# Transformer block: local attention, convolution branch, router and sixteen gated experts

A Trainium2 kernel in Tile, and a series of changes to it. Each change is traced through the code, then its result is given.

The kernel projects a normalised input into q, k, v and a gated convolution branch, splitting operands into a rounded high part and a low residual so that `mm3` can recover precision. An attention loop of 128 tiles then runs `scores`, `transposes` and `values` at staggered steps, with convolution statistics and `w_out` splitting hung beside it through `on`. A second loop over 16 token blocks combines both branches, stores the residual and the normalised rows, and computes router affinities and ranks before the experts run. Large tiles share the 22 `s` slots of `big`, medium ones the eight `e2` slots of `sm`, columns four slots per tag of `tiny`, and matmul results eight PSUM banks. Tile supplies the semaphores and releases a slot once every access of its tile is done, and loads issued through `load` carry an extra dependency on the latest TensorE instruction.

## The inputs

The reference program's inputs, by name, type and shape:

~~~text
x: float32 [1, 2048, 1024]
norm1_g: float32 [1, 1024]
w_in: float32 [1, 1024, 2560]
rpb: float32 [1, 8, 15, 31]
conv_w: float32 [1, 31, 512]
conv_b: float32 [1, 512]
conv_ln_g: float32 [1, 512]
conv_ln_b: float32 [1, 512]
attn_out_g: float32 [1, 512]
conv_out_g: float32 [1, 512]
w_out: float32 [1, 1024, 1024]
norm2_g: float32 [1, 1024]
w_router: float32 [1, 1024, 16]
w_gate: float32 [1, 16, 1024, 2048]
w_up: float32 [1, 16, 1024, 2048]
w_down: float32 [1, 16, 2048, 1024]
final_g: float32 [1024]
~~~

## The kernel

This version passes the check below. Parts that the changes do not touch are left out, as marked.

~~~python
from contextlib import ExitStack
import concourse.bass as bass
import concourse.tile as tile
from concourse import mybir
from concourse.masks import make_identity
from concourse._compat import with_exitstack
F32 = mybir.dt.float32
F32R = mybir.dt.float32r
BF16 = mybir.dt.bfloat16
I32 = mybir.dt.int32
AF = mybir.ActivationFunctionType
ALU = mybir.AluOpType
AX = mybir.AxisListType
P = 128
T = 2048
D = 1024
H = 8
E = 16
FF = 2048
CAP = 256
EPS = 1e-6
NEG = -1.0e30
BIG = 1024.0
EULER = 2.718281828459045
N_SLOTS = 22
NORM_POOL = 2
POOL_LO = 1
LAG = 9
RG = [(0, 0, 12), (1, 4, 16), (1, 12, 16), (2, 20, 12)]
RV_ROWS = [12, 16, 12]
CB = [(0, 0, 24), (1, 8, 32), (1, 24, 32), (2, 40, 24)]
CV_COLS = [24, 32, 24]
CBO = [0, 3, 1, 2]
TB_OFF = [0, 1920, 960]
TB_W = 3200
PV_G1, PV_CW, PV_CB, PV_OG = 0, 8, 132, 136
PV_N = 144
C_ONES, C_TRI, C_IOTA, C_BASE, C_AUX = 0, 128, 256, 512, 528
C_N = 528 + 32
# ... lines 40 to 56 left out
):
    nc = tc.nc
    ctx.enter_context(tc.manual_schedule())
    const = ctx.enter_context(tc.tile_pool(name="const", bufs=1))
    dram = ctx.enter_context(tc.tile_pool(name="dram", bufs=1, space=bass.MemoryType.DRAM))
    psum = ctx.enter_context(tc.tile_pool(name="psum", bufs=8, space=bass.MemoryType.PSUM))
    tiny = ctx.enter_context(tc.tile_pool(name="tiny", bufs=4))
    sm = ctx.enter_context(tc.tile_pool(name="sm", bufs=8))
    big = ctx.enter_context(tc.tile_pool(name="big", bufs=N_SLOTS))
    counter = [0]
    def uid(s):
        counter[0] += 1
        return f"{s}{counter[0]}"
    def slot(shape, dt=F32):
        return big.tile(shape, dt, tag="s", name=uid("s"))
    def e2(shape, dt=F32):
        return sm.tile(shape, dt, tag="e2", name=uid("e"))
    def col(n=1, dt=F32, tag="c"):
        return tiny.tile([P, n], dt, tag=f"{tag}{n}", name=uid("c"))
    def bank(shape, dt=F32):
        return psum.tile(shape, dt, tag="b", name=uid("b"))
    pe = [None]
    def mm(o, l, r, start, stop):
        pe[0] = nc.tensor.matmul(o, l, r, start=start, stop=stop)
    def tr(o, i, idt):
        pe[0] = nc.tensor.transpose(o, i, idt)
    def load(dst, src):
        i = nc.sync.dma_start(dst, src)
        tc.add_manual_dep(
            i.ins, pe[0].ins.name, mybir.DependencyInfo(mybir.DependencyClass.Sync, mybir.DependencyReason.DATA),
            reason="load order",
        )
    def mm3(o, lh, ll, rh, rl, start, stop):
        mm(o, lh, rh, start, False)
        mm(o, lh, rl, False, False)
        mm(o, ll, rh, False, stop)
    def split(hi, lo, src):
        nc.scalar.activation(hi, src, AF.Copy)
        nc.vector.tensor_tensor(lo, src, hi.bitcast(F32), op=ALU.subtract)
    ident = const.tile([P, P], F32, name="ident")
    make_identity(nc, ident)
    pv_sb = const.tile([P, PV_N], F32, tag="pv", name="pv_sb")
    nc.sync.dma_start(pv_sb, pv)
    nhalf = const.tile([P, 8], F32, name="nhalf")
    nc.gpsimd.memset(nhalf, -0.5)
    one = const.tile([P, 1], F32, name="one")
    nc.gpsimd.memset(one, 1.0)
    euler = const.tile([P, E], F32, name="euler")
    nc.gpsimd.memset(euler, EULER)
    def rsqrt_mean(ss, n, k=1, r=None):
        a = col(k)
        nc.vector.tensor_scalar(a, ss, 1.0 / n, EPS, op0=ALU.mult, op1=ALU.add)
        if r is None:
            r = col(k)
        nc.gpsimd.tensor_tensor(out=r, in0=a, in1=nhalf[:, :k], op=ALU.pow)
        return r
    qh_scr = dram.tile([H * 64, T], F32R, name="qh_scr")
    ql_scr = dram.tile([H * 64, T], F32R, name="ql_scr")
    kh_scr = dram.tile([H * 64, T], F32R, name="kh_scr")
    kl_scr = dram.tile([H * 64, T], F32R, name="kl_scr")
    v_scr = dram.tile([H, 4, 64, 8, P], F32R, name="v_scr")
    dw_scr = dram.tile([4, P, 4, 512], F32, name="dw_scr")
    y_scr = dram.tile([4, P, 4, 512], F32, name="y_scr")
    acc = dram.tile([T, D], F32, name="acc")
    h2_scr = dram.tile([T, D], F32, name="h2_scr")
    hT = []
    def load_xT(c):
        ts_ = []
        for dh in range(2):
            t = slot([P, 4, 512])
            nc.sync.dma_start(
                t, xT[dh * 512 : (dh + 1) * 512, c * 512 : (c + 1) * 512].rearrange("(a p) t -> p a t", p=P)
            )
            ts_.append(t)
        return ts_
    def load_x(c):
        ts_ = []
        for hf in range(2):
            t = slot([P, 2, D])
            r0 = c * 512 + hf * 256
            nc.sync.dma_start(t, x[r0 : r0 + 256, :].rearrange("(a p) d -> p a d", p=P))
            ts_.append(t)
        return ts_
    def norm_scale(xs):
        ms = col(4, tag="ms")
        for j in range(4):
            t = xs[j // 2][:, j % 2, :]
            nc.scalar.activation(t, t, AF.Square, accum_out=ms[:, j : j + 1])
        return rsqrt_mean(ms, D, 4)
    def spread(r):
        rb = bank([P, 512])
        for j in range(4):
            tr(rb[:, j * P : (j + 1) * P], r[:, j : j + 1].to_broadcast([P, P]), ident)
        return rb
    def norm_apply(c, xt, rb):
        parts = [(slot([P, 4, 512], F32R), slot([P, 4, 512], F32R)) for _ in xt]
        def rest(k):
            dh, bs = k // 2, slice(2 * (k % 2), 2 * (k % 2) + 2)
            hi, lo = parts[dh]
            eng = nc.gpsimd if k == POOL_LO and c else nc.vector
            eng.tensor_tensor(out=lo[:, bs], in0=xt[dh][:, bs], in1=hi[:, bs].bitcast(F32), op=ALU.subtract)
        for k in range(4):
# ... lines 159 to 169 left out
    def load_w(*cols):
        raw = const.tile([P, 8, 256], F32, tag="ab", name=uid("raw"))
        n = 256 // len(cols)
        for s, f0 in enumerate(cols):
            nc.sync.dma_start(
                raw[:, :, s * n : (s + 1) * n], w_in[:, f0 : f0 + n].rearrange("(d p) f -> p d f", p=P)
            )
        return raw
    def split_w(raw, s, eng=None):
        w = slot([P, 2, 8, P], F32R)
        v = raw[:, :, s * P : (s + 1) * P]
        nc.scalar.activation(w[:, 0], v, AF.Copy)
        (eng or nc.gpsimd).tensor_tensor(out=w[:, 1], in0=v, in1=w[:, 0].bitcast(F32), op=ALU.subtract)
        return w
    def proj(ps, w, c, permute=False):
        for d in range(8):
            rh, rl = hT[c][d // 4][0][:, d % 4, :], hT[c][d // 4][1][:, d % 4, :]
            if permute:
                rh = rh.rearrange("p (r b c) -> p b r c", r=8, b=4)
                rl = rl.rearrange("p (r b c) -> p b r c", r=8, b=4)
            mm3(ps, w[:, 0, d, :], w[:, 1, d, :], rh, rl, d == 0, d == 7)
    fill, later = [], []
    now, credit = [0], [0.0]
    def pump(t):
        now[0] += t
        credit[0] += t
        while fill and credit[0] >= fill[0][0]:
            cost, f = fill.pop(0)
            credit[0] -= cost
            f()
        if not fill:
            credit[0] = 0.0
        while later and later[0][0] <= now[0]:
            later.pop(0)[1]()
    def conv_block(i, u):
        a = slot([P, T])
        tap_w = lambda k: pv_sb[:, PV_CW + i * 31 + k : PV_CW + i * 31 + k + 1]
        def first():
            nc.vector.tensor_scalar(
                a, u, tap_w(15), pv_sb[:, PV_CB + i : PV_CB + i + 1], op0=ALU.mult, op1=ALU.add
            )
        def tap(k):
            sh = k - 15
            s, e = max(0, -sh), T - max(0, sh)
            nc.vector.scalar_tensor_tensor(
                a[:, s:e], u[:, s + sh : e + sh], tap_w(k), a[:, s:e], op0=ALU.mult, op1=ALU.add
            )
        def to_tokens(b):
            ps = bank([P, 4, P])
            for j in range(4):
                tr(ps[:, j, :], a[:, (b * 4 + j) * P : (b * 4 + j + 1) * P], ident)
            st = e2([P, 4, P])
            nc.scalar.activation(st, ps, AF.Copy)
            nc.scalar.dma_start(dw_scr[b, :, :, i * P : (i + 1) * P], st)
        def finish():
            for b in range(4):
                later.append((now[0] + LAG + 4 * b, lambda b=b: to_tokens(b)))
        return [(1.3, first)] + [(2.3, lambda k=k: tap(k)) for k in range(31) if k != 15] + [(0, finish)]
    def a_or_g(w, c):
        ps = bank([P, 512])
        proj(ps, w, c)
        return ps
    def gate_a(i, u, wa, wg, c, between=None):
        pg = a_or_g(wg, c)
        sg = e2([P, 512])
        nc.scalar.activation(sg, pg, AF.Sigmoid)
        if between:
            between()
        pa = a_or_g(wa, c)
        nc.vector.tensor_tensor(u[:, c * 512 : (c + 1) * 512], pa, sg, op=ALU.mult)
    def q_part(b, w, c):
        ps = bank([P, 512])
        proj(ps, w, c, permute=True)
        hi, lo = e2([P, 512], F32R), e2([P, 512], F32R)
        nc.scalar.activation(hi, ps, AF.Copy, scale=0.125)
        nc.vector.scalar_tensor_tensor(lo, ps, 0.125, hi.bitcast(F32), op0=ALU.mult, op1=ALU.subtract)
        cs = slice(c * 512, (c + 1) * 512)
        nc.sync.dma_start(qh_scr[b * P : (b + 1) * P, cs].bitcast(F32), hi.bitcast(F32))
        nc.sync.dma_start(ql_scr[b * P : (b + 1) * P, cs].bitcast(F32), lo.bitcast(F32))
    def k_part(b, w, c):
        ps = bank([P, 512])
        proj(ps, w, c)
        hi, lo = e2([P, 512], F32R), e2([P, 512], F32R)
        split(hi, lo, ps)
        cs = slice(c * 512, (c + 1) * 512)
        nc.sync.dma_start(kh_scr[b * P : (b + 1) * P, cs].bitcast(F32), hi.bitcast(F32))
        nc.sync.dma_start(kl_scr[b * P : (b + 1) * P, cs].bitcast(F32), lo.bitcast(F32))
    def v_part(hh, wh, wl, t):
        c, j = divmod(t, 4)
        ps = bank([P, 256])
        for d in range(8):
            lh = hT[c][d // 4][0][:, d % 4, j * P : (j + 1) * P]
            ll = hT[c][d // 4][1][:, d % 4, j * P : (j + 1) * P]
            mm3(ps, lh, ll, wh[:, d, :], wl[:, d, :], d == 0, d == 7)
        st = e2([P, 4, P], F32R)
        parts = st.rearrange("p (a b) (k d) -> p a (b k) d", b=2, k=2)
        split(parts[:, :, 0::3], parts[:, :, 1:3], ps.rearrange("p (a b d) -> p a b d", a=2, b=2))
        r0 = 2 * (t % 2)
        nc.scalar.dma_start(
            v_scr[hh * 4 : (hh + 1) * 4, r0 : r0 + 2, :, t // 2, :].rearrange("h r c d -> (r c) h d").bitcast(F32),
            st.bitcast(F32),
        )
    heads = {}
    tbs, vts = {}, {}
    def load_qk(h):
        qt = slot([P, T], F32R)
        hs = slice(h * 64, (h + 1) * 64)
        for scr, o in ((qh_scr, (h % 2) * 64), (ql_scr, (1 - h % 2) * 64)):
            load(qt[o : o + 64].bitcast(F32), scr[hs].bitcast(F32))
        kh = slot([P, T], F32R)
        load(kh.bitcast(F32), kh_scr[hs].bitcast(F32).unsqueeze(0).to_broadcast([2, 64, T]))
        heads[h] = [qt, kh, None]
    def load_kl(h):
        kl = slot([P, T], F32R)
        load(kl.bitcast(F32), kl_scr[h * 64 : (h + 1) * 64].bitcast(F32).unsqueeze(0).to_broadcast([2, 64, T]))
        heads[h][2] = kl
    def load_v(h, k):
        vt = slot([P, 2, 8, P], F32R)
        for j, cb in enumerate(CBO[2 * k : 2 * k + 2]):
            _, c0, ncol = CB[cb]
            load(vt[: 4 * ncol, j].bitcast(F32), v_scr[h, :, c0 : c0 + ncol].bitcast(F32))
            vts[h, cb] = vt[:, j]
    def load_tb(h, k):
        o, w = ((0, TB_OFF[1]), (TB_OFF[1], TB_W - TB_OFF[1]))[k]
        t = slot([P, w])
        load(t, tb[h, :, o : o + w])
        tbs[h, k] = t
    jobs = [("q", 1), ("a", 1), ("q", 2), ("q", 3), ("a", 2), ("k", 0), ("k", 1), ("a", 3), ("k", 2), ("k", 3), ("v", 0), ("v", 1)]
    ws, raws = {}, {}
    def fetch(n):
        kind, i = jobs[n]
        if kind == "a":
            raws[n] = load_w(2048 + i * P, 1536 + i * P)
        elif kind == "v":
            raws[n] = load_w(1024 + i * 256)
        elif i % 2 == 0:
            raws[n] = raws[n + 1] = load_w(512 * (kind == "k") + i * P)
    def prepare(n):
        kind, i = jobs[n]
        raw = raws.pop(n)
        if kind == "v":
            wh, wl = slot([P, 8, 256], F32R), slot([P, 8, 256], F32R)
            nc.scalar.activation(wh, raw, AF.Copy)
            nc.gpsimd.tensor_tensor(out=wl, in0=raw, in1=wh.bitcast(F32), op=ALU.subtract)
            ws[n] = (wh, wl)
        elif kind == "a":
            ws[n] = [split_w(raw, 0), split_w(raw, 1)]
        else:
            ws[n] = [split_w(raw, i % 2)]
    xs, xts = {}, {}
# ... lines 320 to 343 left out
    fill += conv_block(0, u)
    for n, (kind, i) in enumerate(jobs):
        if n + 1 < len(jobs):
            fetch(n + 1)
        w = ws.pop(n)
        if kind == "a":
            u = slot([P, T])
        for c in range(4):
# ... lines 352 to 356 left out
            elif kind == "v":
# ... lines 358 to 362 left out
                if i == 1:
# ... lines 364 to 366 left out
                    elif c == 1:
                        load_tb(0, 0)
                        load_tb(0, 1)
                        load_v(0, 0)
            else:
                (q_part if kind == "q" else k_part)(i, w[0], c)
                pump(4.4)
        if kind == "a":
            fill += conv_block(i, u)
    attn = [slot([P, T]) for _ in range(4)]
    ys, ymv, wo = {}, {}, {}
    def conv_load(c):
        ys[c] = slot([P, 4, 512])
        ymv[c] = col(8, tag="mv")
        load(ys[c], dw_scr[c])
    def conv_stats(c, t):
        bst = col(6, tag="bs")
        nc.vector.bn_stats(bst, ys[c][:, t])
        nc.vector.bn_aggr(ymv[c][:, 2 * t : 2 * t + 2], bst)
    def conv_rstd(c):
        ymv[c, "r"] = rsqrt_mean(ymv[c].rearrange("p (r k) -> p r k", k=2)[:, :, 1], 1.0, 4)
    def conv_norm(c, t):
        y = ys[c][:, t]
        nc.vector.tensor_scalar(
            y, y, ymv[c][:, 2 * t : 2 * t + 1], ymv[c, "r"][:, t : t + 1], op0=ALU.subtract, op1=ALU.mult
        )
        nc.gpsimd.tensor_tensor(out=y, in0=y, in1=ln_gb[:, 0], op=ALU.mult)
        nc.gpsimd.tensor_tensor(out=y, in0=y, in1=ln_gb[:, 1], op=ALU.add)
    def conv_store(c):
        nc.gpsimd.dma_start(y_scr[c], ys[c])
    def wo_load(b):
        raw = slot([P, 2, D])
        load(raw, w_out[b * 256 : (b + 1) * 256, :].rearrange("(e p) f -> p e f", p=P))
        wo[b] = [None, None, raw]
    def wo_lead(b, s, k):
        if wo[b][0] is None:
            wo[b][0:2] = slot([P, 2, D], F32R), slot([P, 2, D], F32R)
        hi, lo, raw = (v[:, s, k * 512 : (k + 1) * 512] for v in wo[b])
        nc.gpsimd.tensor_scalar(hi, raw, pv_sb[:, PV_OG + b * 2 + s : PV_OG + b * 2 + s + 1], None, op0=ALU.mult)
    def wo_rest(b, s, k):
        hi, lo, raw = (v[:, s, k * 512 : (k + 1) * 512] for v in wo[b])
        g = pv_sb[:, PV_OG + b * 2 + s : PV_OG + b * 2 + s + 1]
        nc.vector.scalar_tensor_tensor(lo, raw, g, hi.bitcast(F32), op0=ALU.mult, op1=ALU.subtract)
    tiles = [(h, cb, rg) for h in range(H) for cb in CBO for rg in range(4)]
    st_p, st_ps, pts, sums, outs = {}, {}, {}, {}, {}
    def scores(i):
        h, cb, rg = tiles[i]
        cv, c0, ncol = CB[cb]
        rv, r0, nr = RG[rg]
        if rg == 0:
            sums[h, cb] = (col(4, tag="nm"), col(4, tag="rs"))
        bt = tbs[h, cv % 2]
        boff = TB_OFF[cv] % TB_OFF[1] + sum(RV_ROWS[:rv]) * ncol
        n = nr * ncol
        qt, kh, kl = heads[h]
        qs = slice((rg * 4 + cb) * P, (rg * 4 + cb + 1) * P)
        ps = bank([P, 512])
        khv = kh.rearrange("p (r c) -> p r c", c=64)[:, r0 : r0 + nr, c0 : c0 + ncol]
        klv = kl.rearrange("p (r c) -> p r c", c=64)[:, r0 : r0 + nr, c0 : c0 + ncol]
        mm(ps[:, :n], qt[:, qs], khv, True, False)
        mm(ps[:, :n], qt[:, qs], klv, False, True)
        nm, rs_ = sums[h, cb]
        s = e2([P, 512])
        nc.vector.tensor_tensor_reduce(
            out=s[:, :n], in0=ps[:, :n], in1=bt[:, boff : boff + n], scale=-1.0, scalar=3.0e38,
            op0=ALU.add, op1=ALU.min, accum_out=nm[:, rg : rg + 1],
        )
        nc.scalar.activation(
            s[:, :n], s[:, :n], AF.Exp, bias=nm[:, rg : rg + 1], scale=-1.0, accum_out=rs_[:, rg : rg + 1]
        )
        st_p[i] = s
    def normed(i):
        h, cb, rg = tiles[i]
        n = RG[rg][2] * CB[cb][2]
        s, rs_ = st_p[i], sums[h, cb][1]
        ri = col(1, tag="ri")
        nc.vector.reciprocal(ri, rs_[:, rg : rg + 1])
        eng = nc.gpsimd if i % NORM_POOL else nc.vector
        eng.tensor_scalar(s[:, :n], s[:, :n], ri, None, op0=ALU.mult)
    def places(v, rg):
        if rg == 0:
            return v[:, 0:5:2].unsqueeze(1)
        if rg == 3:
            return v[:, 11:16:2].unsqueeze(1)
        return v[:, 3 + (rg - 1) * 4 : 9 + (rg - 1) * 4].rearrange("p (a b) q -> p a b q", a=2)[:, :, 0::2]
    def transposes(i):
        h, cb, rg = tiles[i]
        nk = 4 * CB[cb][2]
        nch = RG[rg][2] // 4
        s = st_p.pop(i)
        ps = bank([P, 4, P])
        for c in range(nch):
# ... lines 459 to 465 left out
    def rests(i):
        hi, lo, src = st_ps.pop(i)
        nc.vector.tensor_tensor(lo, src, hi.bitcast(F32), op=ALU.subtract)
    def values(i):
# ... lines 470 to 474 left out
        for g in ((0, 1, 2), (3, 4), (5, 6), (7,))[k]:
            r0, nr = ((0, 1), (0, 2), (0, 2), (1, 2), (1, 2), (2, 2), (2, 2), (3, 1))[g]
            at = 15 if g == 7 else 2 * g
            for p, part in enumerate(pts[h, cb]):
                nc_mm = nc.tensor.matmul(
                    o[:, r0 : r0 + nr], vt[:nk, g], part[:nk, at : at + nr],
                    start=g == 0 and p == 0, stop=g == 7 and p == 1, skip_group_check=True,
                )
                pe[0] = nc_mm
        if k == 3:
            del pts[h, cb]
            a = (h % 2) * 64
            mine, rest = slice(a, a + 64), slice(64 - a, 128 - a)
            t = e2([P, 4, P])
            nc.scalar.activation(t[mine], o[rest], AF.Copy)
            dst = attn[h // 2][mine].rearrange("p (r b c) -> p r b c", b=4, c=16)[:, :, cb]
            ov, tv = (v[mine].rearrange("p g (r c) -> p (g r) c", c=16) for v in (outs.pop((h, cb)), t))
            nc.vector.tensor_tensor(dst, ov, tv, op=ALU.add)
    gains = const.tile([P, 2 * D], F32, tag="ab", name="gains")
    nc.scalar.dma_start(gains, rows[0:2048].partition_broadcast(P))
    ln_gb, g2 = gains[:, 0:D].rearrange("p (a d) -> p a d", a=2), gains[:, D : 2 * D]
    wr = const.tile([P, 8, E], F32, name="wr")
    nc.scalar.dma_start(wr, w_router.rearrange("p (d e) -> p d e", d=8))
    aff = const.tile([P, 16, E], F32, name="aff")
    ranorm, rcnorm = (const.tile([P, 16], F32, name=n) for n in ("ranorm", "rcnorm"))
    ma, mc, ym, yr, xm, hts, r2s, exs, ara = {}, {}, {}, {}, {}, {}, {}, {}, {}
    def stage_x(t):
        xm[t] = slot([P, 2, D])
        nc.sync.dma_start(xm[t][:, 0], x[t * P : (t + 1) * P, :])
    def stage_y(t):
        ym[t] = e2([P, 512])
        nc.sync.dma_start(ym[t], y_scr[t // 4, :, t % 4])
    def stage_z(t):
        nc.scalar.activation(ym[t], ym[t], AF.Silu)
        junk = e2([P, 512])
        ss = col(2, tag="ys")
        nc.scalar.activation(junk, ym[t], AF.Square, accum_out=ss[:, 0:1])
        yr[t] = rsqrt_mean(ss[:, 0:1], 512, r=rcnorm[:, t : t + 1])
    def stage_a(u):
        ts_ = slice(u * 256, (u + 1) * 256)
        m = slot([P, 2, 4, 256], F32R)
        for b in range(4):
            nc.scalar.activation(m[:, 0, b], attn[b][:, ts_], AF.Copy)
            nc.vector.tensor_tensor(m[:, 1, b], attn[b][:, ts_], m[:, 0, b].bitcast(F32), op=ALU.subtract)
        for t in range(2):
            ma[2 * u + t] = m[:, :, :, t * P : (t + 1) * P]
    def stage_q(t):
        sq = e2([P, 4, P])
        for b in range(4):
            nc.scalar.activation(sq[:, b], attn[b][:, t * P : (t + 1) * P], AF.Square)
        ps = bank([P, 2])
        for b in range(4):
            mm(ps[:, 0:1], sq[:, b], one, b == 0, b == 3)
        ara[t] = rsqrt_mean(ps[:, 0:1], 512, r=ranorm[:, t : t + 1])
    def stage_b(t):
        y = ym.pop(t)
        if t % 2 == 0:
            m = slot([P, 2, 2, 4, P], F32R)
            mc[t], mc[t + 1] = m[:, 0], m[:, 1]
        m = mc[t]
        ps = bank([P, 4, P])
        for j in range(4):
            tr(ps[:, j, :], y[:, j * P : (j + 1) * P], ident)
        split(m[:, 0], m[:, 1], ps)
    def stage_c(t, n, first=0):
        ns = slice(n * 512, (n + 1) * 512)
        for part in range(2):
            ps = bank([P, 512])
            for e in range(4):
                wh, wl = wo[(0 if part else 2) + e // 2][0:2]
                lh, ll = (v[:, k, e] for v in ((ma if part else mc)[t],) for k in range(2))
                mm3(ps, lh, ll, wh[:, e % 2, ns], wl[:, e % 2, ns], e == 0, e == 3)
            if part == 0 and n == 0:
                stage_q(t)
            nc.vector.scalar_tensor_tensor(
                xm[t][:, 0, ns], ps, (ara if part else yr)[t], xm[t][:, 0, ns], op0=ALU.mult, op1=ALU.add
            )
        if n:
            ss = col(2, tag="ss")
            nc.scalar.activation(xm[t][:, 1], xm[t][:, 0], AF.Square, accum_out=ss[:, 0:1])
            r2s[t] = rsqrt_mean(ss[:, 0:1], D)
    def stage_h(t):
        xt = xm[t]
        nc.sync.dma_start(acc[t * P : (t + 1) * P, :], xt[:, 0])
        nc.vector.scalar_tensor_tensor(xt[:, 1], xt[:, 0], r2s.pop(t), g2, op0=ALU.mult, op1=ALU.mult)
        nc.sync.dma_start(h2_scr[t * P : (t + 1) * P, :], xt[:, 1])
    def stage_d(t):
        xt = xm.pop(t)
        if t % 2 == 0:
            hts[t] = slot([P, 2, 8, P])
            hts[t + 1] = hts[t][:, 1]
            hts[t] = hts[t][:, 0]
        ht = hts[t]
        for b in range(2):
            ps = bank([P, 4, P])
            for j in range(4):
                tr(ps[:, j, :], xt[:, 1, (b * 4 + j) * P : (b * 4 + j + 1) * P], ident)
            if b == 0:
                nc.scalar.activation(ht[:, 0:4], ps, AF.Copy)
            else:
                nc.vector.tensor_copy(ht[:, 4:8], ps)
    def stage_r(t):
        ht = hts.pop(t)
        lg = bank([P, E])
        for d in range(8):
            mm(lg, ht[:, d], wr[:, d, :], d == 0, d == 7)
        mx = col()
        nc.vector.tensor_reduce(mx, lg, axis=AX.X, op=ALU.max)
        ex = col(E, tag="ex")
        nc.vector.tensor_scalar(ex, lg, mx, None, op0=ALU.subtract)
        nc.gpsimd.tensor_tensor(out=ex, in0=euler, in1=ex, op=ALU.pow)
        exs[t] = ex
    def stage_s(t):
        ex = exs.pop(t)
        sx = col()
        nc.vector.tensor_reduce(sx, ex, axis=AX.X, op=ALU.add)
        rx = col()
        nc.vector.reciprocal(rx, sx)
        nc.vector.tensor_scalar(aff[:, t, :], ex, rx, None, op0=ALU.mult)
    row0, rk, wins = [], [], {}
    def stage_k(t):
        if t == 0:
            row0.append(slot([P, 16, P]))
            rk.append(bank([P, 16]))
            mm(rk[0], ones16, zero16, True, False)
        a = aff[:, t, 0:1]
        ps = bank([P, P])
        tr(ps, a.to_broadcast([P, P]), ident)
        row = row0[0][:, t]
        nc.scalar.activation(row, ps, AF.Copy)
        w = []
        for k in range((t + 7) // 8):
            n = min(8, t - 8 * k)
            g = e2([P, 8, P], BF16)
            nc.vector.tensor_scalar(
                g[:, :n], row0[0][:, 8 * k : 8 * k + n], a, None, op0=ALU.is_lt, op1=ALU.add,
                accum_out=cnt[:, t, k : k + 1],
            )
            w += [g[:, j] for j in range(n)]
        eq, g = e2([P, P]), e2([P, P], BF16)
        nc.vector.scalar_tensor_tensor(eq, row, a, tri, op0=ALU.is_equal, op1=ALU.mult)
        nc.vector.scalar_tensor_tensor(g, row, a, eq, op0=ALU.is_lt, op1=ALU.add)
        wins[t] = w + [g]
    def stage_l(t):
        for j, g in enumerate(wins.pop(t)):
            mm(rk[0][:, j : j + 1], g, ones16[:, 0:1], False, j == t == 15)
    NT_ = len(tiles)
    LS, LT = 6, 2
    beside = {}
    def on(i, *fs):
        beside.setdefault(i, []).extend(fs)
    for c in range(4):
        o = 12 * c
        on(o, lambda c=c: conv_load(c))
        for t in range(4):
            on(o + 7 + t, lambda c=c, t=t: conv_stats(c, t))
            on(o + 12 + t, lambda c=c, t=t: conv_norm(c, t))
        on(o + 10, lambda c=c: conv_rstd(c))
        on(o + 16, lambda c=c: conv_store(c))
    for k, b in enumerate((2, 3, 0, 1)):
        on((98, 106, 112, 118)[k], lambda b=b: wo_load(b))
        for n in range(4):
            i = (104, 109, 115, 121)[k] + n
            on(i, lambda b=b, n=n: wo_lead(b, n // 2, n % 2))
            on(i + 2, lambda b=b, n=n: wo_rest(b, n // 2, n % 2))
    on(112, lambda: stage_y(0), lambda: stage_y(1))
    on(119, lambda: stage_x(0))
    on(121, lambda: stage_x(1))
    on(120, lambda: stage_y(2))
    on(124, lambda: stage_z(0))
    on(125, lambda: stage_z(1))
    on(127, lambda: stage_b(0))
    for i in range(-LS, NT_):
        if -4 <= i < 0:
            v_part(1, *w, 16 + i)
            pump(100)
        if 0 <= i + LT < NT_:
            transposes(i + LT)
        j = i + LS
        if j < NT_:
            h, k = divmod(j, 16)
# ... lines 656 to 673 left out
        if i >= 0:
            values(i)
        for f in beside.pop(i, []):
            f()
    stage_a(0)
    cs_t = e2([P, 512])
    nc.sync.dma_start(cs_t, cst[:, 0:512])
    small = const.tile([P, 2 * PV_N], BF16, tag="pv", name="small")
    nc.vector.tensor_copy(small[:, 0 : 2 * P], cs_t[:, C_ONES : C_ONES + 2 * P])
    ones16, tri = small[:, 0:P], small[:, P : 2 * P]
    levels = const.tile([P, 15], I32, name="levels")
# ... lines 685 to 687 left out
    cnt = const.tile([P, 16, 2], F32, name="cnt")
    nc.vector.memset(cnt, 0.0)
    def gate_parts(ts_, e0, g):
        rest = e2([P, 16, g])[:, ts_]
        av = aff[:, ts_, e0 : e0 + g]
        gv = [aux[:, ts_, e0 : e0 + g, 2 + k] for k in range(3)]
        nc.vector.tensor_copy(gv[0], av)
        nc.vector.tensor_tensor(rest, av, gv[0], op=ALU.subtract)
        nc.vector.tensor_copy(gv[1], rest)
        nc.vector.tensor_tensor(gv[2], rest, gv[1], op=ALU.subtract)
    def route(e0, g, bits):
        thr = const.tile([P, g], I32, name=uid("thr"))
        state = {}
        steps = []
        def begin():
            nc.vector.memset(thr, 0)
        def offer(b, nb):
            k = (1 << nb) - 1
            lv = tiny.tile([P, k], I32, tag=f"lv{e0}", name=uid("lv"), bufs=1)
            nc.vector.tensor_scalar(lv, levels[:, :k], b, None, op0=ALU.logical_shift_left)
            cand = tiny.tile([P, k, g], I32, tag=f"cand{e0}", name=uid("cd"), bufs=1)
            nc.vector.tensor_tensor(
                cand, thr[:, :].unsqueeze(1).to_broadcast([P, k, g]), lv[:, :].unsqueeze(2).to_broadcast([P, k, g]),
                op=ALU.bitwise_or,
            )
# ... lines 713 to 717 left out
            red = tiny.tile([P, k, g], BF16, tag=f"red{e0}", name=uid("rd"), bufs=2)
# ... lines 719 to 721 left out
        def count(b, nb):
            tot = bank([P, (1 << nb) - 1, g])
            mm(tot, ones16, state["red"], True, True)
            state["tot"] = tot
        def take(b, nb):
            k = (1 << nb) - 1
            kf = tiny.tile([P, k, g], F32, tag=f"kf{e0}", name=uid("kf"), bufs=1)
            nc.vector.tensor_scalar(kf, state["tot"], CAP - 0.5, None, op0=ALU.is_ge)
            keep = tiny.tile([P, g], I32, tag=f"kp{e0}", name=uid("kp"), bufs=1)
            with nc.allow_low_precision("counts up to 15"):
                nc.vector.tensor_reduce(keep, kf.rearrange("p k g -> p g k"), axis=AX.X, op=ALU.add)
            nc.vector.scalar_tensor_tensor(thr, keep, b, thr, op0=ALU.logical_shift_left, op1=ALU.bitwise_or)
# ... lines 734 to 738 left out
            def step(b=b, nb=nb, prev=prev):
                if prev is None:
                    begin()
                else:
                    take(*prev)
                offer(b, nb)
# ... lines 745 to 747 left out
        def choose():
            take(*prev)
            sel = e2([P, 2, 17, g], BF16)
            state["sel"] = sel
            for k, op in ((0, ALU.is_gt), (1, ALU.is_equal)):
                nc.vector.tensor_tensor(
                    sel[:, k, 0:16], av, thr.bitcast(F32).unsqueeze(1).to_broadcast([P, 16, g]), op=op,
                )
            nc.vector.memset(sel[:, :, 16], 0.0)
        def before():
            sel = state["sel"]
            pre = bank([P, 2, 17, g])
            mm(pre, tri, sel, True, False)
            for t in range(16):
                mm(
                    pre[:, :, t + 1 : 17], ones16, sel[:, :, t].unsqueeze(2).to_broadcast([P, 2, 16 - t, g]),
                    False, t == 15,
                )
            state["pre"] = pre
        def place():
            sel, pre = state["sel"], state["pre"]
            ngt = tiny.tile([P, g], F32, tag=f"ngt{e0}", name=uid("ng"), bufs=1)
            nc.vector.tensor_copy(ngt, pre[:, 0, 16])
            pg, pe_, ke = e2([P, 16, g]), e2([P, 16, g]), e2([P, 16, g])
            nc.vector.scalar_tensor_tensor(pg, pre[:, 0, 0:16], -BIG, sel[:, 0, 0:16], op0=ALU.add, op1=ALU.mult)
            nc.vector.tensor_tensor(pe_, pre[:, 1, 0:16], ngt[:, :].unsqueeze(1).to_broadcast([P, 16, g]), op=ALU.add)
            nc.vector.scalar_tensor_tensor(ke, pe_, float(CAP), sel[:, 1, 0:16], op0=ALU.is_lt, op1=ALU.mult)
            nc.vector.scalar_tensor_tensor(pe_, pe_, -BIG, ke, op0=ALU.add, op1=ALU.mult)
            nc.vector.scalar_tensor_tensor(slots[:, :, e0 : e0 + g], pg, BIG, pe_, op0=ALU.add, op1=ALU.add)
            gate_parts(slice(0, 16), e0, g)
        return steps + [(choose, before), (place, lambda: None)]
    ids, gates, hot = {}, {}, {}
    def one_hot(e, ts_):
        if e not in hot:
            hot[e] = slot([P, 16, 256], BF16)
        for t in ts_:
            nc.vector.tensor_scalar(hot[e][:, t], iota, slots[:, t, e : e + 1], None, op0=ALU.is_equal)
# ... lines 785 to 803 left out
    def gather_rows(dst, src, idx):
        for hf in range(2):
            nc.gpsimd.indirect_dma_start(
                out=dst[:, hf, :], out_offset=None, in_=src,
                in_offset=bass.IndirectOffsetOnAxis(ap=idx[hf][:, :1], axis=0),
            )
    def gather(e):
        xs_raw[e] = slot([P, 2, D])
        gather_rows(xs_raw[e], h2_scr[:, :], ids[e])
    def turn(e, b):
        if b == 0:
            xsT[e] = (slot([P, 8, 256], F32R), slot([P, 8, 256], F32R))
        hi, lo = xsT[e]
        ps = bank([P, 2, 256])
        for hf in range(2):
            for j in range(2):
                d = b * 2 + j
                tr(ps[:, j, hf * P : (hf + 1) * P], xs_raw[e][:, hf, d * P : (d + 1) * P], ident)
        split(hi[:, b * 2 : b * 2 + 2], lo[:, b * 2 : b * 2 + 2], ps)
    raw_w, hl_w = {}, {}
    def load_part(u, part):
        e, k = divmod(u, 8)
        fs = slice(k * 256, (k + 1) * 256)
        if part < 2:
            raw = slot([P, 8, 256])
            load(raw, (w_gate, w_up)[part][e][:, fs].rearrange("(d p) f -> p d f", p=P))
        else:
            raw = slot([P, 2, D])
            load(raw, w_down[e][fs, :].rearrange("(c p) m -> p c m", p=P))
        raw_w[u, part] = raw
    def split_part(u, part, k):
        if k == 0:
            shape = [P, 8, 256] if part < 2 else [P, 2, D]
            hl_w[u, part] = (slot(shape, F32R), slot(shape, F32R))
        split(*(v.rearrange("p a b -> p (a b)")[:, k * 1024 : (k + 1) * 1024] for v in (*hl_w[u, part], raw_w[u, part])))
        if k == 1 and 0 < u < NU - 2:
            load_part(u + 2, part)
    hid = {}
    accs = {}
    def up_chunk(e, j):
        u = e * 8 + j // 2
        xh, xl = xsT[e]
        fs = slice((j % 2) * P, (j % 2 + 1) * P)
        ps = bank([P, 2, 256])
        for i in range(2):
            wh, wl = hl_w[u, i]
            for d in range(8):
                mm3(ps[:, i], wh[:, d, fs], wl[:, d, fs], xh[:, d], xl[:, d], d == 0, d == 7)
        return ps
    def act_chunk(e, j, ps):
        s = e2([P, 256])
        nc.scalar.activation(s, ps[:, 0], AF.Silu)
        nc.vector.tensor_tensor(s, s, ps[:, 1], op=ALU.mult)
        h = e2([P, 2, 256], F32R)
        split(h[:, 0], h[:, 1], s)
        hid[e, j] = h
    def down_chunk(e, j):
        if j == 0:
            accs[e] = [bank([P, 512]) for _ in range(4)]
        h = hid.pop((e, j))
        wh, wl = hl_w[e * 8 + j // 2, 2]
        for m in range(2):
# ... lines 866 to 871 left out
                )
    def finish_expert(e):
        eo = slot([P, 2, D])
        for m in range(2):
            for n in range(2):
                dst = eo[:, m, n * 512 : (n + 1) * 512]
                g = gates[e][:, m : m + 1]
                if n == 0:
                    nc.scalar.activation(dst, accs[e][m * 2 + n], AF.Copy, scale=g)
                else:
                    nc.vector.tensor_scalar(dst, accs[e][m * 2 + n], g, None, op0=ALU.mult)
            nc.gpsimd.indirect_dma_start(
                out=acc[:, :], out_offset=bass.IndirectOffsetOnAxis(ap=ids[e][m][:, :1], axis=0),
                in_=eo[:, m, :], in_offset=None, compute_op=ALU.add,
            )
    NU = E * 8
    order = [(p_, k) for p_ in range(3) for k in range(2)]
    for t in range(0, 16):
        if t + 3 < 16:
            stage_y(t + 3)
        if t + 1 < 16:
            stage_b(t + 1)
        if t % 2 == 1 and t < 15:
            stage_a((t + 1) // 2)
        if t >= 1:
            stage_h(t - 1)
        if t + 2 < 16:
            stage_z(t + 2)
        if t >= 2:
            stage_s(t - 2)
        stage_c(t, 0)
        if t >= 1:
            stage_d(t - 1)
        if t + 2 < 16:
            stage_x(t + 2)
        if t >= 2:
            stage_k(t - 2)
        stage_c(t, 1)
        if t >= 1:
            stage_r(t - 1)
        if t >= 2:
            stage_l(t - 2)
        if t >= 11:
            load_part(*((0, 0), (0, 1), (0, 2), (1, 0), (1, 1))[t - 11])
    base = e2([P, 48])
    nc.sync.dma_start(base, cst[:, C_BASE : C_BASE + 48])
    load_part(1, 2)
    stage_h(15)
    tables = const.tile([P, 4 * D], BF16, tag="ab", name="tables")
    iota = tables[:, 0:256]
    aux = tables[:, 256 : 256 + 16 * E * 5].rearrange("p (t e k) -> p t e k", t=16, e=E)
    slots = tables[:, 256 + 16 * E * 5 : 256 + 16 * E * 7].bitcast(F32).rearrange("p (t e) -> p t e", e=E)
    stage_s(14)
    stage_d(15)
    nc.vector.tensor_copy(iota, cs_t[:, C_IOTA : C_IOTA + 256])
    nc.vector.tensor_copy(
        aux[:, :, :, 0:2], base[:, 16:48].rearrange("p (t k) -> p t k", k=2).unsqueeze(2).to_broadcast([P, 16, E, 2]),
    )
    stage_k(14)
# ... lines 931 to 937 left out
    stage_l(15)
    c0 = col(16, tag="ct")
    nc.vector.tensor_tensor(c0, cnt[:, :, 0], cnt[:, :, 1], op=ALU.add)
    nc.vector.tensor_tensor(c0, base[:, 0:16], c0, op=ALU.subtract)
    nc.vector.tensor_tensor(slots[:, :, 0], c0, rk[0], op=ALU.add)
    one_hot(0, range(16))
    gate_parts(slice(15, 16), 0, 1)
# ... lines 945 to 953 left out
    def at(j, f, when=todo):
        when.setdefault(j, []).append(f)
    def steps_at(j, steps):
        for k, (f, g) in enumerate(steps):
            at(j + k, f)
            at(j + k + 1, g, early)
# ... lines 960 to 962 left out
    def final_load(t):
        y = slot([P, 2, D])
        nc.sync.dma_start(y[:, 0], acc[t * P : (t + 1) * P, :])
        fin[t] = y
    def final_norm(t):
        y = fin[t]
        ss = col(2, tag="ss")
        nc.scalar.activation(y[:, 1], y[:, 0], AF.Square, accum_out=ss[:, 0:1])
        fin[t, "r"] = rsqrt_mean(ss[:, 0:1], D)
    def final_store(t):
        y = fin.pop(t)
        nc.vector.scalar_tensor_tensor(y[:, 1], y[:, 0], fin.pop((t, "r")), last["fg"], op0=ALU.mult, op1=ALU.mult)
        nc.sync.dma_start(out[t * P : (t + 1) * P, :], y[:, 1])
    last = {}
    def last_begin():
        last["fg"] = slot([P, D])
        nc.sync.dma_start(last["fg"], rows[T : T + D].partition_broadcast(P))
        last["mine"] = slot([P, 2, D])
        gather_rows(last["mine"], acc[:, :], ids[E - 1])
# ... lines 982 to 1031 left out
_ARGS = [
# ... lines 1033 to 1053 left out
def _constants():
    import numpy as np
    p = np.arange(P)
    cst = np.zeros((P, C_N), np.float32)
    cst[:, C_ONES : C_ONES + P] = 1
    cst[:, C_TRI : C_TRI + P] = p[:, None] < p[None, :]
    cst[:, C_IOTA : C_IOTA + 256] = np.arange(256)
    cst[:, C_BASE : C_BASE + 16] = np.arange(16) * P
    for t in range(16):
        cst[:, C_AUX + 2 * t] = t
        cst[:, C_AUX + 2 * t + 1] = p
    return cst
# ... lines 1066 to 1096 left out
def kernel(**inputs):
# ... lines 1098 to 1104 left out
    for name in _ARGS:
        v = laid[name]
        arrays[f"in_{name}_dram"] = v
        args.append(nc.dram_tensor(f"in_{name}_dram", v.shape, _mybir.dt.from_np(v.dtype), kind="ExternalInput").ap())
    args.append(nc.dram_tensor("out_0_dram", (T, D), _mybir.dt.float32, kind="ExternalOutput").ap())
# ... lines 1110 to 1114 left out
~~~

## The check

Each version is built for the chip and then run in the instruction-level simulator with its race detector on. The run must end, and the outputs must be finite and agree with the reference within bounds. A version can fail by a data race (a PSUM bank conflict among them), a semaphore race, a deadlock, NaN or inf, wrong values, a read of memory that it has not written, or a refusal by the build. The simulator fills memory that was never written with NaN and refuses most reads of bytes that still belong to an earlier tile. Tile gives a tile its slot at its first write; tiles of one tag take their slots in the order in which the code first writes them, while other ready work may be reordered; a deadlock over slots is found when the kernel is built.

## Change 1, to the kernel above

~~~diff
--- before.py
+++ after.py
@@ -280,8 +280,11 @@
         load(kh.bitcast(F32), kh_scr[hs].bitcast(F32).unsqueeze(0).to_broadcast([2, 64, T]))
         heads[h] = [qt, kh, None]
     def load_kl(h):
-        kl = slot([P, T], F32R)
-        load(kl.bitcast(F32), kl_scr[h * 64 : (h + 1) * 64].bitcast(F32).unsqueeze(0).to_broadcast([2, 64, T]))
+        if h % 2 == 0:
+            kl = slot([P, T], F32R)
+            load(kl.bitcast(F32), kl_scr[h * 64 : (h + 2) * 64, :].bitcast(F32))
+        else:
+            kl = heads[h - 1][2]
         heads[h][2] = kl
     def load_v(h, k):
         vt = slot([P, 2, 8, P], F32R)
@@ -419,6 +422,7 @@
         boff = TB_OFF[cv] % TB_OFF[1] + sum(RV_ROWS[:rv]) * ncol
         n = nr * ncol
         qt, kh, kl = heads[h]
+        off = (h % 2) * 64
         qs = slice((rg * 4 + cb) * P, (rg * 4 + cb + 1) * P)
         ps = bank([P, 512])
         khv = kh.rearrange("p (r c) -> p r c", c=64)[:, r0 : r0 + nr, c0 : c0 + ncol]
@@ -887,6 +891,8 @@
     NU = E * 8
     order = [(p_, k) for p_ in range(3) for k in range(2)]
     for t in range(0, 16):
+        if t + 2 < 16:
+            stage_x(t + 2)
         if t + 3 < 16:
             stage_y(t + 3)
         if t + 1 < 16:
@@ -902,8 +908,6 @@
         stage_c(t, 0)
         if t >= 1:
             stage_d(t - 1)
-        if t + 2 < 16:
-            stage_x(t + 2)
         if t >= 2:
             stage_k(t - 2)
         stage_c(t, 1)
~~~

The change loads one `kl` tile per pair of heads, one head in each partition half, defines an unused `off` in `scores`, and moves `stage_x(t + 2)` to the top of the loop. Two things are to be checked: whether the full-height `klv` matmul keeps each head's scores within bounds, and whether the 22 `s` slots cover the earlier `xm` tile until `stage_d` releases an older one.

`load_qk` puts the high part of q at partitions `(h % 2) * 64` of `qt` and the low part in the other half. The shared tile holds head `h`'s low k rows in the half with that head's high q. The full-height product therefore keeps the wanted term and adds low q times the neighbour's low k, two rounding residuals, an order that `mm3` omits. Scores stay within bounds.

At `t` = 13, `stage_x(15)`, `stage_b(14)` and `stage_a(7)` follow each other. Slots then held: `attn` 4, `wo` high and low 8, `row0` 1, `xm[12]` to `xm[15]` 4, `ma` for blocks 12 and 13 1, `mc` for 12 to 15 2, `load_part` tiles from `t` = 11 and 12 2. That is 22, and `m` needs a 23rd.

ScalarE's copy into `m[:, 0, b]` waits. On VectorE, strict FIFO by the Trainium skill's PSUM page, the subtraction needing that copy precedes `stage_h(12)`. Without it `stage_d(12)` cannot free `xm[12]`, and `stage_c(13, 1)`, which would free `ma` and `mc`, stands behind those transposes. No slot returns.

Verdict: it deadlocks.

Result: the version deadlocked.

~~~text
DeadlockException: Deadlock detected!
Tile s1506_8351 (needed by I-8352, InstActivation from kernel.py::521) is waiting for a slot of tag 's' of pool 'big' (bufs=22); all of that tag's slots are held by s1016_5965, s1017_5966, s1047_6087, s1048_6088, s1087_6233, s1088_6234, s1123_6377, s1124_6378, s1201_6794, s1415_7884, s1442_8029, s1444_8033, s1446_8041, s1473_8188, s1474_8190, s1502_8339, s1503_8341, s1504_8343, s325_3270, s326_3271, s327_3272, s328_3273.
If the tiles on a line above must be live at the same time, raise bufs= for their tag or give some of them another tag.
  line 1114, in kernel: with _tile.TileContext(nc) as tc:
~~~

## Change 2, to the kernel above

~~~diff
--- before.py
+++ after.py
@@ -280,8 +280,11 @@
         load(kh.bitcast(F32), kh_scr[hs].bitcast(F32).unsqueeze(0).to_broadcast([2, 64, T]))
         heads[h] = [qt, kh, None]
     def load_kl(h):
-        kl = slot([P, T], F32R)
-        load(kl.bitcast(F32), kl_scr[h * 64 : (h + 1) * 64].bitcast(F32).unsqueeze(0).to_broadcast([2, 64, T]))
+        if h % 2 == 0:
+            kl = slot([P, T], F32R)
+            load(kl.bitcast(F32), kl_scr[h * 64 : (h + 2) * 64, :].bitcast(F32))
+        else:
+            kl = heads[h - 1][2]
         heads[h][2] = kl
     def load_v(h, k):
         vt = slot([P, 2, 8, P], F32R)
@@ -419,12 +422,13 @@
         boff = TB_OFF[cv] % TB_OFF[1] + sum(RV_ROWS[:rv]) * ncol
         n = nr * ncol
         qt, kh, kl = heads[h]
+        off = (h % 2) * 64
         qs = slice((rg * 4 + cb) * P, (rg * 4 + cb + 1) * P)
         ps = bank([P, 512])
         khv = kh.rearrange("p (r c) -> p r c", c=64)[:, r0 : r0 + nr, c0 : c0 + ncol]
-        klv = kl.rearrange("p (r c) -> p r c", c=64)[:, r0 : r0 + nr, c0 : c0 + ncol]
+        klv = kl.rearrange("p (r c) -> p r c", c=64)[off : off + 64, r0 : r0 + nr, c0 : c0 + ncol]
         mm(ps[:, :n], qt[:, qs], khv, True, False)
-        mm(ps[:, :n], qt[:, qs], klv, False, True)
+        mm(ps[:, :n], qt[off : off + 64, qs], klv, False, True)
         nm, rs_ = sums[h, cb]
         s = e2([P, 512])
         nc.vector.tensor_tensor_reduce(
@@ -631,10 +635,10 @@
             on(o + 12 + t, lambda c=c, t=t: conv_norm(c, t))
         on(o + 10, lambda c=c: conv_rstd(c))
         on(o + 16, lambda c=c: conv_store(c))
-    for k, b in enumerate((2, 3, 0, 1)):
-        on((98, 106, 112, 118)[k], lambda b=b: wo_load(b))
+    for b in range(4):
+        on((58, 66, 90, 106)[b], lambda b=b: wo_load(b))
         for n in range(4):
-            i = (104, 109, 115, 121)[k] + n
+            i = (68, 76, 98, 114)[b] + (2 * n if b < 3 else n)
             on(i, lambda b=b, n=n: wo_lead(b, n // 2, n % 2))
             on(i + 2, lambda b=b, n=n: wo_rest(b, n // 2, n % 2))
     on(112, lambda: stage_y(0), lambda: stage_y(1))
@@ -887,6 +891,8 @@
     NU = E * 8
     order = [(p_, k) for p_ in range(3) for k in range(2)]
     for t in range(0, 16):
+        if t + 2 < 16:
+            stage_x(t + 2)
         if t + 3 < 16:
             stage_y(t + 3)
         if t + 1 < 16:
@@ -902,8 +908,6 @@
         stage_c(t, 0)
         if t >= 1:
             stage_d(t - 1)
-        if t + 2 < 16:
-            stage_x(t + 2)
         if t >= 2:
             stage_k(t - 2)
         stage_c(t, 1)
~~~

The change shares one `kl` tile per pair of heads, limits the second `scores` matmul to 64 partitions, moves most of the `wo` work earlier, and hoists `stage_x(t + 2)` to the loop top. Two things are to be checked: whether `qt[off : off + 64]` and `klv` hold the same head's matching rows, and whether the `s` slots suffice when `stage_x` precedes `stage_a` and `stage_d`.

For head `h`, `load_qk` writes `qh_scr` to partitions `(h % 2) * 64` of `qt`, which is `off`. The pair tile has rows of the even head at partitions 0 to 63 and of the odd head at 64 to 127, so `klv` from `off` is head `h` too. The 64-row product is high q times low k of one head, and only the product of two residuals is dropped. The rows match.

In the token loop at `t` = 13, `stage_x(15)` now takes its slot before `stage_a(7)`. The `s` tiles held are `attn` 4, split `wo` 8, `row0` 1, `xm[12]` to `xm[15]` 4, one `ma` and two `mc` tiles 3, and the loads of `t` = 11 and 12, 2. All 22 are taken when the first write of `m` comes up.

The copy into `m` stops ScalarE. The squares of `stage_q(13)` queue behind it, so TensorE stops inside `stage_c(13, 0)`, before the `stage_d(12)` transposes that release `xm[12]`. `stage_c(13, 1)`, last reader of `ma[13]` and `mc[13]`, is later still. Every release waits on `m`, and `m` waits on a release.

Verdict: it deadlocks.

Result: the version deadlocked.

~~~text
DeadlockException: Deadlock detected!
Tile s1506_8351 (needed by I-8352, InstActivation from kernel.py::521) is waiting for a slot of tag 's' of pool 'big' (bufs=22); all of that tag's slots are held by s1085_6224, s1086_6225, s1201_6794, s1415_7884, s1442_8029, s1444_8033, s1446_8041, s1473_8188, s1474_8190, s1502_8339, s1503_8341, s1504_8343, s325_3270, s326_3271, s327_3272, s328_3273, s805_5158, s806_5159, s853_5345, s854_5346, s989_5856, s990_5857.
If the tiles on a line above must be live at the same time, raise bufs= for their tag or give some of them another tag.
  line 1114, in kernel: with _tile.TileContext(nc) as tc:
~~~

## Change 3, to the kernel above

~~~diff
--- before.py
+++ after.py
@@ -103,11 +103,10 @@
     nc.gpsimd.memset(one, 1.0)
     euler = const.tile([P, E], F32, name="euler")
     nc.gpsimd.memset(euler, EULER)
-    def rsqrt_mean(ss, n, k=1, r=None):
+    def rsqrt_mean(ss, n, k=1):
         a = col(k)
         nc.vector.tensor_scalar(a, ss, 1.0 / n, EPS, op0=ALU.mult, op1=ALU.add)
-        if r is None:
-            r = col(k)
+        r = col(k)
         nc.gpsimd.tensor_tensor(out=r, in0=a, in1=nhalf[:, :k], op=ALU.pow)
         return r
     qh_scr = dram.tile([H * 64, T], F32R, name="qh_scr")
@@ -280,8 +279,11 @@
         load(kh.bitcast(F32), kh_scr[hs].bitcast(F32).unsqueeze(0).to_broadcast([2, 64, T]))
         heads[h] = [qt, kh, None]
     def load_kl(h):
-        kl = slot([P, T], F32R)
-        load(kl.bitcast(F32), kl_scr[h * 64 : (h + 1) * 64].bitcast(F32).unsqueeze(0).to_broadcast([2, 64, T]))
+        if h % 2 == 0:
+            kl = slot([P, T], F32R)
+            load(kl.bitcast(F32), kl_scr[h * 64 : (h + 2) * 64, :].bitcast(F32))
+        else:
+            kl = heads[h - 1][2]
         heads[h][2] = kl
     def load_v(h, k):
         vt = slot([P, 2, 8, P], F32R)
@@ -419,12 +421,13 @@
         boff = TB_OFF[cv] % TB_OFF[1] + sum(RV_ROWS[:rv]) * ncol
         n = nr * ncol
         qt, kh, kl = heads[h]
+        off = (h % 2) * 64
         qs = slice((rg * 4 + cb) * P, (rg * 4 + cb + 1) * P)
         ps = bank([P, 512])
         khv = kh.rearrange("p (r c) -> p r c", c=64)[:, r0 : r0 + nr, c0 : c0 + ncol]
-        klv = kl.rearrange("p (r c) -> p r c", c=64)[:, r0 : r0 + nr, c0 : c0 + ncol]
+        klv = kl.rearrange("p (r c) -> p r c", c=64)[off : off + 64, r0 : r0 + nr, c0 : c0 + ncol]
         mm(ps[:, :n], qt[:, qs], khv, True, False)
-        mm(ps[:, :n], qt[:, qs], klv, False, True)
+        mm(ps[:, :n], qt[off : off + 64, qs], klv, False, True)
         nm, rs_ = sums[h, cb]
         s = e2([P, 512])
         nc.vector.tensor_tensor_reduce(
@@ -496,8 +499,7 @@
     wr = const.tile([P, 8, E], F32, name="wr")
     nc.scalar.dma_start(wr, w_router.rearrange("p (d e) -> p d e", d=8))
     aff = const.tile([P, 16, E], F32, name="aff")
-    ranorm, rcnorm = (const.tile([P, 16], F32, name=n) for n in ("ranorm", "rcnorm"))
-    ma, mc, ym, yr, xm, hts, r2s, exs, ara = {}, {}, {}, {}, {}, {}, {}, {}, {}
+    ma, mc, ym, yr, xm, hts, r2s, exs, asq, ara = {}, {}, {}, {}, {}, {}, {}, {}, {}, {}
     def stage_x(t):
         xm[t] = slot([P, 2, D])
         nc.sync.dma_start(xm[t][:, 0], x[t * P : (t + 1) * P, :])
@@ -509,23 +511,23 @@
         junk = e2([P, 512])
         ss = col(2, tag="ys")
         nc.scalar.activation(junk, ym[t], AF.Square, accum_out=ss[:, 0:1])
-        yr[t] = rsqrt_mean(ss[:, 0:1], 512, r=rcnorm[:, t : t + 1])
+        yr[t] = rsqrt_mean(ss[:, 0:1], 512)
     def stage_a(u):
         ts_ = slice(u * 256, (u + 1) * 256)
         m = slot([P, 2, 4, 256], F32R)
+        sq = [e2([P, 2, 256]) for _ in range(2)]
         for b in range(4):
             nc.scalar.activation(m[:, 0, b], attn[b][:, ts_], AF.Copy)
             nc.vector.tensor_tensor(m[:, 1, b], attn[b][:, ts_], m[:, 0, b].bitcast(F32), op=ALU.subtract)
+            nc.scalar.activation(sq[b // 2][:, b % 2], attn[b][:, ts_], AF.Square)
         for t in range(2):
             ma[2 * u + t] = m[:, :, :, t * P : (t + 1) * P]
+            asq[2 * u + t] = [sq[b // 2][:, b % 2, t * P : (t + 1) * P] for b in range(4)]
     def stage_q(t):
-        sq = e2([P, 4, P])
-        for b in range(4):
-            nc.scalar.activation(sq[:, b], attn[b][:, t * P : (t + 1) * P], AF.Square)
         ps = bank([P, 2])
-        for b in range(4):
-            mm(ps[:, 0:1], sq[:, b], one, b == 0, b == 3)
-        ara[t] = rsqrt_mean(ps[:, 0:1], 512, r=ranorm[:, t : t + 1])
+        for b, q in enumerate(asq.pop(t)):
+            mm(ps[:, 0:1], q, one, b == 0, b == 3)
+        ara[t] = rsqrt_mean(ps[:, 0:1], 512)
     def stage_b(t):
         y = ym.pop(t)
         if t % 2 == 0:
@@ -631,10 +633,10 @@
             on(o + 12 + t, lambda c=c, t=t: conv_norm(c, t))
         on(o + 10, lambda c=c: conv_rstd(c))
         on(o + 16, lambda c=c: conv_store(c))
-    for k, b in enumerate((2, 3, 0, 1)):
-        on((98, 106, 112, 118)[k], lambda b=b: wo_load(b))
+    for b in range(4):
+        on((58, 66, 90, 106)[b], lambda b=b: wo_load(b))
         for n in range(4):
-            i = (104, 109, 115, 121)[k] + n
+            i = (68, 76, 98, 114)[b] + (2 * n if b < 3 else n)
             on(i, lambda b=b, n=n: wo_lead(b, n // 2, n % 2))
             on(i + 2, lambda b=b, n=n: wo_rest(b, n // 2, n % 2))
     on(112, lambda: stage_y(0), lambda: stage_y(1))
@@ -887,6 +889,8 @@
     NU = E * 8
     order = [(p_, k) for p_ in range(3) for k in range(2)]
     for t in range(0, 16):
+        if t + 2 < 16:
+            stage_x(t + 2)
         if t + 3 < 16:
             stage_y(t + 3)
         if t + 1 < 16:
@@ -902,8 +906,6 @@
         stage_c(t, 0)
         if t >= 1:
             stage_d(t - 1)
-        if t + 2 < 16:
-            stage_x(t + 2)
         if t >= 2:
             stage_k(t - 2)
         stage_c(t, 1)
~~~

The change shares `kl` per head pair, moves most of the `wo` work and `stage_x` earlier, computes the squares in `stage_a`, and puts `yr` and `ara` in `col` tiles instead of `rcnorm` and `ranorm`. Two things are to be checked: whether the four `c1` buffers cover every live `yr` and `ara` beside the temporaries, and whether the eight `e2` buffers cover the `asq` tiles until `stage_q`.

`col(1)` has the tag `c1` with four buffers. `stage_z(0)` and `stage_z(1)` leave `yr[0]` and `yr[1]` there before the token loop. At `t` = 0, `stage_z(2)` adds `yr[2]`, its temporary `a` being released after the `pow`. `stage_c(0, 0)` then calls `stage_q(0)`, where `rsqrt_mean` writes a new `a`, the fourth tile, and the `pow` must write `r`, the fifth.

That `a` is freed only by the same `pow`. `yr[0]` is last read in `stage_c(0, 1)`. Its VectorE instruction stands behind the `part` 1 instruction of `stage_c(0, 0)`, which reads `ara[0]`, the very `r` that has no slot. The Trainium skill's PSUM page makes that queue strict FIFO. `yr[1]` and `yr[2]` are read at `t` = 1 and 2. The circle is closed.

At this step `e2` holds `cs_t`, `ym[2]`, `ym[3]` and two `sq` tiles, five of eight, so it does not stop here. A second fault, `stage_x(15)` ahead of `stage_a(7)` with 22 `s` slots full, lies at `t` = 13; `c1` runs out at `t` = 0.

Verdict: it deadlocks.

Result: the version deadlocked.

~~~text
DeadlockException: Deadlock detected!
Tile c1160_6534 (needed by I-6535, InstTensorTensor from kernel.py::110) is waiting for a slot of tag 'c1' of pool 'tiny' (bufs=4); all of that tag's slots are held by c1137_6434, c1142_6452, c1156_6512, c1159_6532.
If the tiles on a line above must be live at the same time, raise bufs= for their tag or give some of them another tag.
  line 1112, in kernel: with _tile.TileContext(nc) as tc:
~~~

## Change 4, to the kernel above

This one passes the check and is taken as given; a later change starts from it.

~~~diff
--- before.py
+++ after.py
@@ -280,8 +280,11 @@
         load(kh.bitcast(F32), kh_scr[hs].bitcast(F32).unsqueeze(0).to_broadcast([2, 64, T]))
         heads[h] = [qt, kh, None]
     def load_kl(h):
-        kl = slot([P, T], F32R)
-        load(kl.bitcast(F32), kl_scr[h * 64 : (h + 1) * 64].bitcast(F32).unsqueeze(0).to_broadcast([2, 64, T]))
+        if h % 2 == 0:
+            kl = slot([P, T], F32R)
+            load(kl.bitcast(F32), kl_scr[h * 64 : (h + 2) * 64, :].bitcast(F32))
+        else:
+            kl = heads[h - 1][2]
         heads[h][2] = kl
     def load_v(h, k):
         vt = slot([P, 2, 8, P], F32R)
@@ -419,12 +422,13 @@
         boff = TB_OFF[cv] % TB_OFF[1] + sum(RV_ROWS[:rv]) * ncol
         n = nr * ncol
         qt, kh, kl = heads[h]
+        off = (h % 2) * 64
         qs = slice((rg * 4 + cb) * P, (rg * 4 + cb + 1) * P)
         ps = bank([P, 512])
         khv = kh.rearrange("p (r c) -> p r c", c=64)[:, r0 : r0 + nr, c0 : c0 + ncol]
-        klv = kl.rearrange("p (r c) -> p r c", c=64)[:, r0 : r0 + nr, c0 : c0 + ncol]
+        klv = kl.rearrange("p (r c) -> p r c", c=64)[off : off + 64, r0 : r0 + nr, c0 : c0 + ncol]
         mm(ps[:, :n], qt[:, qs], khv, True, False)
-        mm(ps[:, :n], qt[:, qs], klv, False, True)
+        mm(ps[:, :n], qt[off : off + 64, qs], klv, False, True)
         nm, rs_ = sums[h, cb]
         s = e2([P, 512])
         nc.vector.tensor_tensor_reduce(
@@ -513,6 +517,7 @@
     def stage_a(u):
         ts_ = slice(u * 256, (u + 1) * 256)
         m = slot([P, 2, 4, 256], F32R)
+        sq = [e2([P, 2, 256]) for _ in range(2)]
         for b in range(4):
             nc.scalar.activation(m[:, 0, b], attn[b][:, ts_], AF.Copy)
             nc.vector.tensor_tensor(m[:, 1, b], attn[b][:, ts_], m[:, 0, b].bitcast(F32), op=ALU.subtract)
@@ -631,10 +636,10 @@
             on(o + 12 + t, lambda c=c, t=t: conv_norm(c, t))
         on(o + 10, lambda c=c: conv_rstd(c))
         on(o + 16, lambda c=c: conv_store(c))
-    for k, b in enumerate((2, 3, 0, 1)):
-        on((98, 106, 112, 118)[k], lambda b=b: wo_load(b))
+    for b in range(4):
+        on((58, 66, 90, 106)[b], lambda b=b: wo_load(b))
         for n in range(4):
-            i = (104, 109, 115, 121)[k] + n
+            i = (68, 76, 98, 114)[b] + (2 * n if b < 3 else n)
             on(i, lambda b=b, n=n: wo_lead(b, n // 2, n % 2))
             on(i + 2, lambda b=b, n=n: wo_rest(b, n // 2, n % 2))
     on(112, lambda: stage_y(0), lambda: stage_y(1))
~~~

## Change 5, to the kernel above

~~~diff
--- before.py
+++ after.py
@@ -280,8 +280,11 @@
         load(kh.bitcast(F32), kh_scr[hs].bitcast(F32).unsqueeze(0).to_broadcast([2, 64, T]))
         heads[h] = [qt, kh, None]
     def load_kl(h):
-        kl = slot([P, T], F32R)
-        load(kl.bitcast(F32), kl_scr[h * 64 : (h + 1) * 64].bitcast(F32).unsqueeze(0).to_broadcast([2, 64, T]))
+        if h % 2 == 0:
+            kl = slot([P, T], F32R)
+            load(kl.bitcast(F32), kl_scr[h * 64 : (h + 2) * 64, :].bitcast(F32))
+        else:
+            kl = heads[h - 1][2]
         heads[h][2] = kl
     def load_v(h, k):
         vt = slot([P, 2, 8, P], F32R)
~~~

The change makes `load_kl` load the low parts of two neighbouring heads into one tile, one per partition half, and lets the odd head reuse it, with `scores` unchanged. Two things are to be checked: whether the full-height product of `qt` and `klv` keeps each head's scores within bounds, and whether the shared `kl` tile stays intact until the odd head's last `scores` call.

`load_qk` writes `qh_scr` at partitions `(h % 2) * 64` of `qt` and `ql_scr` in the other half. The new load puts rows `h * 64` to `(h + 2) * 64` of `kl_scr` on partitions 0 to 127, so an even head's low k lies at 0 and an odd head's at 64. In both cases high q meets its own head's low k. The other half multiplies low q by the neighbour's low k, where it should be the head's own. Both are products of two rounding residuals, the order that `mm3` leaves out of every projection, so the scores stay within bounds.

The 128 rows are exactly the block that the `k_part(b, w, c)` calls store for `b` = `h // 2`, and `h` = 6 ends at row 512, the height of `kl_scr`. Only an even head calls `slot` and `load`; nothing else writes the tile.

The odd head's `scores` matmuls read it through `heads[h][2]`, and Tile's release waits for every access, theirs included. `tiles` runs through the even head and then at once through the odd one, so a pair's tile fills no more `s` slots than the two it replaces, and four `kl` tiles stand for eight. The tile stays intact to the pair's last `scores`.

Verdict: it passes the check.

Result: the version passed the check.

## Change 6, on top of change 4

~~~diff
--- before.py
+++ after.py
@@ -513,11 +513,10 @@
         junk = e2([P, 512])
         ss = col(2, tag="ys")
         nc.scalar.activation(junk, ym[t], AF.Square, accum_out=ss[:, 0:1])
-        yr[t] = rsqrt_mean(ss[:, 0:1], 512, r=rcnorm[:, t : t + 1])
+        yr[t] = rsqrt_mean(ss[:, 0:1], 512)
     def stage_a(u):
         ts_ = slice(u * 256, (u + 1) * 256)
         m = slot([P, 2, 4, 256], F32R)
-        sq = [e2([P, 2, 256]) for _ in range(2)]
         for b in range(4):
             nc.scalar.activation(m[:, 0, b], attn[b][:, ts_], AF.Copy)
             nc.vector.tensor_tensor(m[:, 1, b], attn[b][:, ts_], m[:, 0, b].bitcast(F32), op=ALU.subtract)
~~~

The change lets `stage_z` take the result of `rsqrt_mean` in a fresh `col` tile instead of a column of `rcnorm`, and removes the `sq` tiles from `stage_a`. Two things are to be checked: whether the four `c1` buffers cover every live `yr` beside the temporaries of `stage_s`, `stage_r` and `rsqrt_mean`, and whether no code reads the `sq` that `stage_a` named.

`rsqrt_mean` without `r` and with `k` at 1 takes two tiles of tag `c1`, which has four buffers: a temporary `a` and the result. `yr[t]` is now such a result, made by `stage_z(t)` two iterations ahead and last read in `stage_c(t, 1)`. At `t` = 2, `stage_h(1)` has released `r2s[1]`, and `stage_z(4)` leaves `yr[2]`, `yr[3]` and `yr[4]`, its `a` gone after the `pow`. `stage_s(0)` writes `sx`, the fourth tile. `nc.vector.reciprocal(rx, sx)` needs a fifth.

`sx` is freed only once that reciprocal has read it. `yr[2]` waits for `stage_c(2, 1)`, whose VectorE instructions come after the reciprocal on a queue that the Trainium skill's PSUM page calls strict FIFO. Its matmul banks also follow the bank of `stage_k(0)`, which transposes `aff`, and `aff` needs `rx`. `yr[3]` and `yr[4]` are read at `t` = 3 and 4. No `c1` slot can return.

The removed `sq` was local to `stage_a`, and no line wrote or read it there. `stage_q` names its own `sq`, so that removal costs nothing, and the loop stops in `stage_s(0)`.

Verdict: it deadlocks.

Result: the version deadlocked.

~~~text
DeadlockException: Deadlock detected!
Tile c1197_6741 (needed by I-6742, InstReciprocal from kernel.py::596) is waiting for a slot of tag 'c1' of pool 'tiny' (bufs=4); all of that tag's slots are held by c1153_6506, c1172_6613, c1195_6737, c1196_6739.
If the tiles on a line above must be live at the same time, raise bufs= for their tag or give some of them another tag.
  line 1114, in kernel: with _tile.TileContext(nc) as tc:
~~~
